# Packed hi/lo stationary operand for the gate-logit product, with a folding matrix in place of the transposes, and an earlier start of the RMS statistics

A Trainium2 kernel in raw Bass, reviewed for correctness before it was run.

## The reference

~~~python
import jax, jax.numpy as jnp
from jax import lax
import numpy as np
D_MODEL = 2048
BATCH = 1
SEQ = 512
DEPTH = 1
N_META = 16
CHUNK = 64
N_HEADS_A = 8
HEAD_DIM_K = 128
HEAD_DIM_V = 128
QK_DIM = N_HEADS_A * HEAD_DIM_K
V_DIM = N_HEADS_A * HEAD_DIM_V
CONV_K = 4
POOL_WINDOWS = (2, 4, 8, 16)
N_POOL_GROUPS = 4
POOL_GROUP_DIM = 256
POOL_DIM = N_POOL_GROUPS * POOL_GROUP_DIM
FFN_DIM = -(-(8 * D_MODEL) // (3 * 256)) * 256
RMS_EPS = 1e-6
L2_EPS = 1e-6
IN_SIZES = (QK_DIM, QK_DIM, V_DIM, V_DIM, N_HEADS_A, N_HEADS_A, POOL_DIM, D_MODEL, D_MODEL)
IN_DIM = QK_DIM * 2 + V_DIM * 2 + N_HEADS_A * 2 + POOL_DIM + D_MODEL * 2
kernel_name = 'hybrid_gated_deltanet_multiscale_pool_block'
def rms_norm(x, w):
    xf = x.astype(jnp.float32)
    y = xf * lax.rsqrt(jnp.mean(xf * xf, axis=-1, keepdims=True) + RMS_EPS)
    return (y * w.astype(jnp.float32)).astype(x.dtype)
def l2_norm(x):
    return x * lax.rsqrt(jnp.sum(x * x, axis=-1, keepdims=True) + L2_EPS)
def causal_dwconv(x, w):
    return lax.conv_general_dilated(
        x, w.astype(x.dtype)[:, None, :], window_strides=(1,), padding=[(CONV_K - 1, 0)],
        dimension_numbers=('NWC', 'WIO', 'NWC'), feature_group_count=x.shape[-1])
def gated_delta_rule_chunked(q, k, v, beta, g):
    B, T, H, DK = q.shape
    DV = v.shape[-1]
    N = T // CHUNK
    def to_chunks(a):
        return a.reshape(B, N, CHUNK, H, a.shape[-1]).transpose(0, 1, 3, 2, 4)
    qc = to_chunks(q * (DK ** -0.5))
    kc = to_chunks(k)
    vc = to_chunks(v)
    bc = beta.reshape(B, N, CHUNK, H).transpose(0, 1, 3, 2)
    gc = jnp.cumsum(g.reshape(B, N, CHUNK, H).transpose(0, 1, 3, 2), axis=-1)
    incl = jnp.tril(jnp.ones((CHUNK, CHUNK), dtype=bool))
    strict = jnp.tril(jnp.ones((CHUNK, CHUNK), dtype=bool), k=-1)
    diff = gc[..., :, None] - gc[..., None, :]
    decay = jnp.exp(jnp.where(incl, diff, -jnp.inf))
    kb = kc * bc[..., None]
    a_mat = jnp.where(strict, jnp.einsum('bnhid,bnhjd->bnhij', kb, kc) * decay, 0.0)
    eye = jnp.broadcast_to(jnp.eye(CHUNK, dtype=jnp.float32), a_mat.shape)
    t_mat = lax.linalg.triangular_solve(a_mat, eye, left_side=True, lower=True, unit_diagonal=True)
    u = jnp.einsum('bnhij,bnhjd->bnhid', t_mat, vc * bc[..., None])
    w = jnp.einsum('bnhij,bnhjd->bnhid', t_mat, kb * jnp.exp(gc)[..., None])
    qk = jnp.einsum('bnhid,bnhjd->bnhij', qc, kc) * decay
    q_dec = qc * jnp.exp(gc)[..., None]
    k_dec = kc * jnp.exp(gc[..., -1:] - gc)[..., None]
    g_last = jnp.exp(gc[..., -1])
    def step(state, inp):
        u_n, w_n, qk_n, qd_n, kd_n, gl_n = inp
        v_new = u_n - jnp.einsum('bhcd,bhde->bhce', w_n, state)
        o_n = jnp.einsum('bhcd,bhde->bhce', qd_n, state) + jnp.einsum('bhij,bhje->bhie', qk_n, v_new)
        state = state * gl_n[..., None, None] + jnp.einsum('bhcd,bhce->bhde', kd_n, v_new)
        return state, o_n
    xs = tuple(jnp.moveaxis(a, 1, 0) for a in (u, w, qk, q_dec, k_dec, g_last))
    s0 = jnp.zeros((B, H, DK, DV), jnp.float32)
    _, o = lax.scan(step, s0, xs)
    return o.transpose(1, 0, 3, 2, 4).reshape(B, T, H, DV)
def causal_multiscale_pool(p):
    B, L, _ = p.shape
    pg = p.reshape(B, L, N_POOL_GROUPS, POOL_GROUP_DIM)
    csum = jnp.cumsum(pg, axis=1)
    t = jnp.arange(L)
    outs = []
    for gi, win in enumerate(POOL_WINDOWS):
        cg = csum[:, :, gi]
        shifted = jnp.pad(cg[:, :L - win], ((0, 0), (win, 0), (0, 0)))
        count = jnp.minimum(t + 1, win).astype(jnp.float32)[None, :, None]
        outs.append((cg - shifted) / count - pg[:, :, gi])
    return jnp.stack(outs, axis=2)
def hybrid_mixer(hn, w_in, conv_w, a_log, dt_bias, o_norm_w, w_proj_a, pool_w, pool_scale, w_proj_b, w_out):
    B, L, _ = hn.shape
    dt = hn.dtype
    split_idx = np.cumsum(IN_SIZES)[:-1].tolist()
    proj = hn @ w_in
    q, k, v, z, b_logit, a_logit, p, gate_a, gate_b = jnp.split(proj, split_idx, axis=-1)
    qkv = jax.nn.silu(causal_dwconv(jnp.concatenate([q, k, v], axis=-1), conv_w)).astype(jnp.float32)
    q, k, v = jnp.split(qkv, [QK_DIM, 2 * QK_DIM], axis=-1)
    q = l2_norm(q.reshape(B, L, N_HEADS_A, HEAD_DIM_K))
    k = l2_norm(k.reshape(B, L, N_HEADS_A, HEAD_DIM_K))
    v = v.reshape(B, L, N_HEADS_A, HEAD_DIM_V)
    beta = jax.nn.sigmoid(b_logit.astype(jnp.float32))
    g = -jnp.exp(a_log.astype(jnp.float32)) * jax.nn.softplus(
        a_logit.astype(jnp.float32) + dt_bias.astype(jnp.float32))
    pad = (-N_META) % CHUNK
    padt = lambda a: jnp.pad(a, ((0, 0), (pad, 0)) + ((0, 0),) * (a.ndim - 2))
    o = gated_delta_rule_chunked(padt(q), padt(k), padt(v), padt(beta), padt(g))[:, pad:]
    zf = z.astype(jnp.float32).reshape(B, L, N_HEADS_A, HEAD_DIM_V)
    o = o * lax.rsqrt(jnp.mean(o * o, axis=-1, keepdims=True) + RMS_EPS) * o_norm_w.astype(jnp.float32) * jax.nn.silu(zf)
    y_a = o.reshape(B, L, V_DIM).astype(dt) @ w_proj_a
    pooled = causal_multiscale_pool(p.astype(jnp.float32))
    zb = jnp.einsum('blgc,gcd->blgd', pooled, pool_w.astype(jnp.float32)).reshape(B, L, POOL_DIM)
    zb = zb * pool_scale.astype(jnp.float32)
    y_b = zb.astype(dt) @ w_proj_b
    merged = jax.nn.sigmoid(gate_a) * y_a + jax.nn.sigmoid(gate_b) * y_b
    return merged @ w_out
def swiglu_ffn(hn, w_gate, w_up, w_down):
    return (jax.nn.silu(hn @ w_gate) * (hn @ w_up)) @ w_down
def setup_inputs(seed: int = 0) -> dict:
    key = jax.random.key(seed)
    ks = jax.random.split(key, 20)
    f32 = jnp.float32
    nrm = lambda k, shape, scale: jax.random.normal(k, shape, f32) * scale
    gain = lambda k, shape: 1.0 + 0.02 * jax.random.normal(k, shape, f32)
    dt_init = jnp.exp(jax.random.uniform(ks[5], (DEPTH, N_HEADS_A), f32, np.log(1e-3), np.log(1e-1)))
    return {
        'x': nrm(ks[0], (BATCH, SEQ, D_MODEL), 1.0),
        'meta_tokens': nrm(ks[1], (N_META, D_MODEL), 1.0),
        'norm_mix_w': gain(ks[2], (DEPTH, D_MODEL)),
        'w_in': nrm(ks[3], (DEPTH, D_MODEL, IN_DIM), D_MODEL ** -0.5),
        'conv_w': nrm(ks[4], (DEPTH, CONV_K, 2 * QK_DIM + V_DIM), CONV_K ** -0.5),
        'a_log': jnp.log(jax.random.uniform(ks[6], (DEPTH, N_HEADS_A), f32, 1.0, 16.0)),
        'dt_bias': dt_init + jnp.log(-jnp.expm1(-dt_init)),
        'o_norm_w': gain(ks[7], (DEPTH, HEAD_DIM_V)),
        'w_proj_a': nrm(ks[8], (DEPTH, V_DIM, D_MODEL), V_DIM ** -0.5),
        'pool_w': nrm(ks[9], (DEPTH, N_POOL_GROUPS, POOL_GROUP_DIM, POOL_GROUP_DIM), POOL_GROUP_DIM ** -0.5),
        'pool_scale': gain(ks[10], (DEPTH, POOL_DIM)),
        'w_proj_b': nrm(ks[11], (DEPTH, POOL_DIM, D_MODEL), POOL_DIM ** -0.5),
        'w_out': nrm(ks[12], (DEPTH, D_MODEL, D_MODEL), D_MODEL ** -0.5),
        'norm_ffn_w': gain(ks[13], (DEPTH, D_MODEL)),
        'w_ffn_gate': nrm(ks[14], (DEPTH, D_MODEL, FFN_DIM), D_MODEL ** -0.5),
        'w_ffn_up': nrm(ks[15], (DEPTH, D_MODEL, FFN_DIM), D_MODEL ** -0.5),
        'w_ffn_down': nrm(ks[16], (DEPTH, FFN_DIM, D_MODEL), FFN_DIM ** -0.5),
        'norm_final_w': gain(ks[17], (D_MODEL,)),
    }
def reference(x, meta_tokens, norm_mix_w, w_in, conv_w, a_log, dt_bias, o_norm_w, w_proj_a, pool_w,
              pool_scale, w_proj_b, w_out, norm_ffn_w, w_ffn_gate, w_ffn_up, w_ffn_down, norm_final_w):
    B = x.shape[0]
    meta = jnp.broadcast_to(meta_tokens.astype(x.dtype)[None], (B, N_META, D_MODEL))
    h = jnp.concatenate([meta, x], axis=1)
    for l in range(DEPTH):
        h = h + hybrid_mixer(rms_norm(h, norm_mix_w[l]), w_in[l], conv_w[l], a_log[l], dt_bias[l], o_norm_w[l],
                             w_proj_a[l], pool_w[l], pool_scale[l], w_proj_b[l], w_out[l])
        h = h + swiglu_ffn(rms_norm(h, norm_ffn_w[l]), w_ffn_gate[l], w_ffn_up[l], w_ffn_down[l])
    h = rms_norm(h, norm_final_w)
    return h[:, N_META:]
_drawn_inputs = setup_inputs
def setup_inputs(seed=0):
    import zlib
    import numpy as np
    out = dict(_drawn_inputs(seed))
    spreads = {}
    factors = {'norm_mix_w': 3.821,
     'o_norm_w': 27.66,
     'pool_scale': 22.708,
     'norm_ffn_w': 14.935,
     'norm_final_w': 7.997}
    for name, (base, spread) in spreads.items():
        noise = np.random.default_rng([zlib.crc32(name.encode()), seed]).standard_normal(out[name].shape)
        drawn = base * np.exp(spread * noise) if base else spread * noise
        out[name] = __import__('jax').numpy.asarray(drawn.astype(out[name].dtype))
    for name, factor in factors.items():
        out[name] = (out[name] * factor).astype(out[name].dtype)
    return out
~~~

## The kernel before

This version passed the check below.

Parts that the change does not touch are left out, as marked.

~~~python
from contextlib import ExitStack
import numpy as np
import concourse.bass as bass
from concourse import mybir
from concourse.alu_op_type import AluOpType as ALU
F32 = mybir.dt.float32
F32R = mybir.dt.float32r
ACT = mybir.ActivationFunctionType
AX = mybir.AxisListType
P = 128
META = 16
SEQ = 512
TOK = META + SEQ
HALF = TOK // 2
D = 2048
KT = D // P
HEADS = 8
QT, K_T, VT = 0, HEADS, 2 * HEADS
CONV = 4
POOL_GROUPS = 4
FFN = 5632
RMS_EPS = 1e-6
L2_EPS = 1e-6
NEG = -1e30
COL_K = HEADS * P
COL_Z = 3 * HEADS * P
COL_AB = COL_Z + HEADS * P
COL_P = COL_AB + 2 * HEADS
COL_GATES = COL_P + POOL_GROUPS * 2 * P
SLOTS = 4
CHUNK = 1024
UNIT = 256
BLOCK = 512
N_A = 3 * HEADS * P // UNIT
N_KV = 2 * HEADS * P // UNIT
N_BESIDE = 2
N_POOL = HEADS * P // UNIT
N_Z = HEADS * P // UNIT
N_GATES = 2 * D // UNIT
N_MERGE = D // UNIT
N_OUT = D // BLOCK
N_FFN = FFN // BLOCK
TT = SEQ // P
CH = SEQ // P
GH = 4
LEVELS = 7
META_LEVELS = 4
N_CONSTS = 19 + 6 * LEVELS
STEPS = 24
BODY_CHUNKS = N_GATES * 4 // CH
PIECE = 24 * BODY_CHUNKS // (2 * STEPS)
FREE = dict(a_copied=2, conv_done=2, qkv_ready=2, gate_freed=2, gates_stored=16, o_stored=1, p_copied=2,
            z_silu=2, z_y=2, z_lo=2, ya_gated=2, yb_gated=2, merged_sum=2, h1_ready=TT, h2_ready=TT,
            silu_ready=2, act_y=2, act_lo=2)
G_A = 0
G_GATES = G_A + N_A * 4
G_P = G_GATES + N_GATES * 4
G_Z = G_P + N_POOL * 4
G_MERGE = G_Z + N_Z * 4
G_OUT = G_MERGE + N_MERGE * 4
G_FFN = G_OUT + N_OUT * 8
G_END = G_FFN + N_FFN * 24
SEMAPHORES = """
rows_landed ab_landed small_landed poolw_landed scalew_landed
consts_built rows_turned vectors_ready vectors_more
x_squared x_rms_a x_rms x_diag x_turned x_weighted x_hi x_lo x_lo_v
h_squared h_summed
# ... lines 68 to 87 left out
def hybrid_block(nc, x, meta_tokens, norm_mix_w, w_in, conv_w, a_log, dt_bias, o_norm_w, w_proj_a, pool_w,
                 pool_scale, w_proj_b, w_out, norm_ffn_w, w_ffn_gate, w_ffn_up, w_ffn_down, norm_final_w, out):
    ctx = ExitStack()
    with ctx:
        S = {n: ctx.enter_context(nc.semaphore(n)) for n in SEMAPHORES}
        landed = [ctx.enter_context(nc.semaphore(f"weights_landed{i}")) for i in range(SLOTS)]
        x_landed = [ctx.enter_context(nc.semaphore(f"x_landed{i}")) for i in range(TT + 1)]
        gates_dram = nc.dram_tensor("gates_dram", [2 * D, SEQ], F32).ap()
# ... lines 96 to 132 left out
        B = [place(f"gdn{i}", [P, GH, P]) for i in range(14)]
        top[0] = tmp_at + 16 * SEQ * 4
        ext_at = top[0]
        gate_out = place("gate_out", [P, 2, SEQ])
        spare = place("spare", [P, 2, SEQ])
        poolw_at = top[0]
        top[0] += POOL_GROUPS * 2 * UNIT * 4
        XB = (B[3], B[13])
        mask_buf = (B[2], B[9])
        kept = B[10]
        xt = [place(f"xt{i}", [P, D], at=qkv_at + i * D * 4) for i in range(TT + 1)]
        x_junk = place("x_junk", [P, D], at=qkv_at + (TT + 1) * D * 4)
        rows_a = place("rows_a", [CONV * 3 * HEADS, P], at=qkv_at + (TT + 2) * D * 4)
        rows_b = place("rows_b", [2 * KT + HEADS + 1, P], at=qkv_at + (TT + 2) * D * 4 + 512)
        xy = [place(f"xy{i}", [P, 4, P], at=tmp_at + i * 2048) for i in range(4)]
        diag = [place(f"diag{i}", [P, P], at=ext_at + 4608 + 512 * i) for i in range(TT + 1)]
        conv_in = [place(f"conv_in{i}", [P, TOK + CONV - 1], at=tmp_at + 20480 + i * 2176) for i in range(2)]
        conv_acc = [place(f"conv_acc{i}", [P, TOK], at=tmp_at + 20480 + (2 + i) * 2176) for i in range(2)]
        ab_raw = place("ab_raw", [P, KT, 2 * HEADS], at=ext_at)
        ab_h = place("ab_h", [P, KT, 2 * HEADS], F32R, at=ext_at + 1024)
        ab_l = place("ab_l", [P, KT, 2 * HEADS], F32R, at=ext_at + 2048)
        lg = place("lg", [P, CH + 1, 2 * HEADS], at=ext_at + 3072)
        ab_t = [place(f"ab_t{i}", [P, CH + 1, HEADS], at=ext_at + 3392 + 192 * i) for i in range(4)]
        alog_b = place("alog_b", [P, HEADS], at=ext_at + 4224)
        dtb_b = place("dtb_b", [P, HEADS], at=ext_at + 4288)
        ab_cm = place("ab_cm", [2 * HEADS, SEQ], at=tmp_at)
        ab_cm_meta = place("ab_cm_meta", [2 * HEADS, HEADS, META], at=tmp_at + 2048)
        keep = place("keep", [P, LEVELS, P], at=poolw_at)
        strict = place("strict", [P, P], at=poolw_at + LEVELS * P * 4)
        meta_upper = place("meta_upper", [P, P], at=tmp_at + 29184)
        meta_block = place("meta_block", [P, P], at=tmp_at + 29184 + 512)
        meta_neg = place("meta_neg", [P, P], at=tmp_at + 29184 + 1024)
        meta_sel = place("meta_sel", [P, HEADS], at=tmp_at + 29184 + 1536)
        meta_u = place("meta_u", [P, HEADS, P], at=ext_at + 4096)
        (m_k, m_v, m_square, m_decay, m_kd, m_beta_v, m_x, m_t, m_nt, m_tt) = (B[i // 4][:, i % 4, :] for i in range(10))
        m_level, m_masks = B[3], B[4]
        o_hi = place("o_hi", [P, HEADS, SEQ], F32R, at=tmp_at)
        o_lo = place("o_lo", [P, HEADS, SEQ], F32R, at=tmp_at + HEADS * SEQ * 4)
        p_in = place("p_in", [P, HEADS, TOK], at=kv_at)
        pooled = place("pooled", [P, HEADS, SEQ], at=v_at)
        zt = place("zt", [P, 2, SEQ], at=ext_at)
        zy = place("zy", [P, 2, SEQ], at=ext_at + 4096)
        zb_hi = place("zb_hi", [P, HEADS, SEQ], F32R, at=kv_at)
        zb_lo = place("zb_lo", [P, HEADS, SEQ], F32R, at=v_at)
        poolw = place("poolw", [P, POOL_GROUPS, 2, UNIT], at=poolw_at)
# ... lines 178 to 196 left out
        PS = ctx.enter_context(nc.psum_tensor("psum", [P, 8, 512], F32))
# ... lines 198 to 245 left out
        def _(sp):
            def load_x(u, src, rows):
                sp.dma_start(xt[u][0:rows, :], src).then_inc(x_landed[u], 16)
            def load(g, g_static, src, k):
                if not (isinstance(g, int) and g < SLOTS):
                    sp.wait_ge(S["lo_ready"], g - (SLOTS - 1))
                s = slot(g_static)
                sp.dma_start(raw[s][:].rearrange("p (k n) -> p k n", k=k), src).then_inc(landed[s], 16)
            for name, count in FREE.items():
                sp.sem_inc(S[name], count)
# ... lines 256 to 264 left out
            for c in range(4):
                load(c, c, w_in_v[:, 4 * c:4 * c + 4, COL_K:COL_K + UNIT], 4)
            sp.dma_start(ab_raw[:, :, :], w_in_v[:, :, COL_AB:COL_AB + 2 * HEADS]).then_inc(S["ab_landed"], 16)
            sp.dma_start(alog_b[:, :], a_log[0].partition_broadcast(P)).then_inc(S["small_landed"], 16)
            sp.dma_start(dtb_b[:, :], dt_bias[0].partition_broadcast(P)).then_inc(S["small_landed"], 16)
# ... lines 270 to 276 left out
            with sp.Fori(0, N_POOL) as u:
                for c in range(4):
                    load(G_P + 4 * u + c, c, w_in_v[:, 4 * c:4 * c + 4, bass.ds(COL_P + UNIT * u, UNIT)], 4)
            sp.wait_ge(S["state_ready"], 2 * CH + 1)
            sp.dma_start(poolw[:, :, :, :], pool_w[0].rearrange("g (k p) d -> p g k d", p=P)).then_inc(S["poolw_landed"], 16)
            with sp.Fori(0, N_Z) as u:
# ... lines 283 to 285 left out
            def merge_unit(u, first):
# ... lines 287 to 294 left out
                sp.dma_start(gate_a[:, :, :], gates_v[:, bass.ds(2 * u, 2), :]).then_inc(S["gate_a_landed"], 16)
                sp.dma_start(gate_b[:, :, :], gates_v[:, bass.ds(KT + 2 * u, 2), :]).then_inc(S["gate_b_landed"], 16)
            merge_unit(0, True)
            with sp.Fori(1, N_MERGE) as u:
# ... lines 299 to 330 left out
            sp.dma_start(scalew[:, :], norm_final_w.partition_broadcast(P)).then_inc(S["scalew_landed"], 16)
            for t in range(TT):
                for i in range(2):
                    cols = slice(D // 2 * i, D // 2 * (i + 1))
                    sp.wait_ge(S["f_scaled"], 2 * t + i + 1)
                    sp.dma_start(out_v[:, t, cols], ot[t][:, cols]).then_inc(S["out_stored"], 16)
            sp.wait_ge(S["out_stored"], 16 * 2 * TT)
        @block.gpsimd
        def _(pool):
            built = [0]
            def const(ins):
                built[0] += 1
                ins.then_inc(S["consts_built"], 1)
                pool.wait_ge(S["consts_built"], built[0])
            const(pool.memset(ident[:], 0.0))
            const(pool.affine_select(out=ident[:], in_=ident[:], compare_op=ALU.not_equal, fill=1.0, base=0,
                                     pattern=[[-1, P]], channel_multiplier=1))
            const(pool.memset(minus_half[:], -0.5))
            def rms_of(u, rows, total, ready, count):
                pool.wait_ge(S[ready], count)
                pool.tensor_scalar(rms_a[0:rows, u:u + 1], total, 1.0 / D, RMS_EPS, ALU.mult, ALU.add) \
                    .then_inc(S["x_rms_a"], 1)
                pool.wait_ge(S["x_rms_a"], u + 1)
                pool.tensor_tensor(rms[0:rows, u:u + 1], rms_a[0:rows, u:u + 1], minus_half[0:rows, 0:1], ALU.pow) \
                    .then_inc(S["x_rms"], 1)
            def lo_quads(u, ybuf, cols, n):
                for q in range(2):
                    pool.wait_ge(S["x_hi"], 4 * u + q + 1)
                    pool.tensor_tensor(hn_lo[:, 4 * q:4 * q + 4, cols], ybuf[q][:, :, 0:n],
                                       hn_hi[:, 4 * q:4 * q + 4, cols].bitcast(F32), ALU.subtract) \
                        .then_inc(S["x_lo"], 1)
            def rms_of_x(u):
                rows = META if u == 0 else P
                rms_of(u, rows, ssq[0:rows, u:u + 1], "x_squared", u + 1)
            rms_of_x(0)
            rms_of_x(1)
            for u in range(TT + 1):
                if 2 <= u + 1 <= TT:
                    rms_of_x(u + 1)
                lo_quads(u, xy, x_tokens(u), META if u == 0 else P)
            const(pool.memset(ones[:], 1.0))
            const(pool.affine_select(out=upper[:], in_=ones[:], compare_op=ALU.is_ge, fill=0.0, base=0,
                                     pattern=[[1, P]], channel_multiplier=-1))
            const(pool.memset(cap[:], 0.0))
            const(pool.affine_select(out=cap[:], in_=cap[:], compare_op=ALU.is_ge, fill=NEG, base=0,
                                     pattern=[[1, P]], channel_multiplier=-1))
            for masks, first, row in ((levels, 0, 1), (keep, 1, 0)):
                const(pool.memset(masks[:], 0.0))
                for l in range(LEVELS):
                    s = 1 << l
                    n = P // (2 * s)
                    m = masks[:, l, :].rearrange("p (n w) -> p n w", w=2 * s)
                    const(pool.memset(m[:, :, s * first:s * (first + 1)], 1.0))
                    const(pool.affine_select(out=m, in_=m, compare_op=ALU.is_ge, fill=0.0, base=-s * row,
                                             pattern=[[-2 * s, n], [0, 2 * s]], channel_multiplier=1))
                    const(pool.affine_select(out=m, in_=m, compare_op=ALU.is_ge, fill=0.0, base=s * (row + 1) - 1,
                                             pattern=[[2 * s, n], [0, 2 * s]], channel_multiplier=-1))
# ... lines 388 to 422 left out
            def gdn_pool(n, hf, following):
# ... lines 424 to 434 left out
                def level_mask(l):
                    if l == 1:
                        pool.wait_ge(S["pt_ready"], v + 1)
                    elif l >= 2:
                        pool.wait_ge(S["x_ready"], LEVELS * v + l - 1)
                    pool.tensor_tensor(mask_buf[l % 2][:], over_heads(levels[:, l, :]), heads_of(beta_k), ALU.mult) \
                        .then_inc(S["mask_ready"], 1)
# ... lines 442 to 445 left out
                for l in range(LEVELS):
                    pool.wait_ge(S["z_ready"], (LEVELS + 1) * v + l + 1)
                    pool.tensor_tensor(kept[:], B[11][:], over_heads(keep[:, l, :]), ALU.mult).then_inc(S["z_kept"], 1)
                    if l + 2 < LEVELS:
# ... lines 450 to 460 left out
            gdn_pool(CH - 1, 1, None)
            pool.wait_ge(S["state_ready"], 2 * CH + 1)
            step = [0]
            def chained(ins):
# ... lines 465 to 496 left out
        def _(act):
            def split(g, g_static):
                s = slot(g_static)
                if isinstance(g, int):
                    act.wait_ge(landed[s], 16 * (g // SLOTS + 1))
                    if g >= SLOTS:
                        act.wait_ge(S["chunk_used"], g - (SLOTS - 1))
                else:
                    act.wait_ge(landed[s], 4 * (g - g_static % SLOTS) + 16)
                    act.wait_ge(S["chunk_used"], g - (SLOTS - 1))
                act.activation(whi[s][:], raw[s][:], ACT.Copy).then_inc(S["hi_ready"], 1)
            def square_tile(u):
                rows = META if u == 0 else P
                act.wait_ge(x_landed[u], 16)
                if u > 0:
                    act.wait_ge(S["x_squared"], u)
                act.activation(x_junk[0:rows, :], xt[u][0:rows, :], ACT.Square, accum_out=ssq[0:rows, u:u + 1]) \
                    .then_inc(S["x_squared"], 1)
            def hi_quads(u, ybuf, cols, n):
                for q in range(4):
                    act.wait_ge(S["x_weighted"], 4 * u + q + 1)
                    act.activation(hn_hi[:, 4 * q:4 * q + 4, cols], ybuf[q][:, :, 0:n], ACT.Copy).then_inc(S["x_hi"], 1)
            square_tile(0)
            square_tile(1)
            act.wait_ge(S["rows_turned"], 1)
            act.activation(vec_a[:], PS[:, 0, 0:CONV * 3 * HEADS], ACT.Copy).then_inc(S["vectors_ready"], 1)
            act.activation(vec_b[:], PS[:, 1, 0:2 * KT + HEADS + 1], ACT.Copy).then_inc(S["vectors_ready"], 1)
            for u in range(TT + 1):
                if 2 <= u + 1 <= TT:
                    square_tile(u + 1)
                hi_quads(u, xy, x_tokens(u), META if u == 0 else P)
                if u >= 2:
                    split(u - 2, u - 2)
            split(SLOTS - 1, SLOTS - 1)
            act.wait_ge(S["ab_landed"], 16)
            act.activation(ab_h[:], ab_raw[:], ACT.Copy).then_inc(S["ab_hi"], 1)
            def a_unit(u, q, beside=lambda c: None):
                for c in range(4):
                    beside(c)
                    if c == 3:
                        for m in range(2):
                            act.wait_ge(*unit_tile(m, "a_done", u, G_A + 4 * u + 3))
                            act.wait_ge(S["conv_done"], FREE["conv_done"] + 2 * u + m - 1)
                            act.activation(conv_in[m][:, CONV - 1:CONV - 1 + TOK].rearrange("p (a b) -> p a b", a=2),
                                           PS[:, 2 * m:2 * m + 2, 0:HALF], ACT.Copy).then_inc(S["a_copied"], 1)
                    split(G_A + 4 * u + c + 4, c)
                for m in range(2):
                    act.wait_ge(S["conv_done"], FREE["conv_done"] + 2 * u + m + 1)
                    act.activation(tile_of(qkv, first_tile(u, q) + m), conv_acc[m][:], ACT.Silu).then_inc(S["qkv_ready"], 1)
            a_unit(0, False)
            act.wait_ge(S["logits_copied"], 1)
            act.activation(b_all[:], lg[:, :, 0:HEADS], ACT.Sigmoid).then_inc(S["ab_act"], 1)
            act.wait_ge(S["small_landed"], 32)
            act.activation(alog_b[:], alog_b[:], ACT.Exp).then_inc(S["ab_act"], 1)
# ... lines 551 to 558 left out
            def meta_act():
# ... lines 560 to 567 left out
                for i in range(2):
                    act.activation(state[:, 4 * i:4 * i + 4, :], bank(4 + i), ACT.Copy).then_inc(S["meta_act"], 1)
                yield
            meta_steps = meta_act()
# ... lines 572 to 574 left out
            def gdn_act(n, hf):
# ... lines 576 to 597 left out
                yield
                act.wait_ge(S["x_ready"], LEVELS * v + 1)
                act.activation(B[1][:], bank(0), ACT.Copy).then_inc(S["v_copied"], 1)
                for _ in range(14):
                    yield
                act.wait_ge(S["vn_product"], v + 1)
                act.activation(B[10][:], bank(3), ACT.Copy).then_inc(S["vn_ready"], 1)
                yield
                act.wait_ge(S["o_ready"], v + 1)
# ... lines 607 to 611 left out
                act.wait_ge(S["o_turned"], v + 1)
                act.activation(qkv[:, h0:h0 + GH, bass.ds(META + P * n, P)], bank(2), ACT.Copy).then_inc(S["o_stored"], 1)
                yield
            def gate_unit(n, u):
# ... lines 616 to 634 left out
            with act.Fori(0, N_POOL) as u:
                for c in range(4):
                    if c == 3:
                        for m in range(2):
                            act.wait_ge(*unit_tile(m, "p_done", u, G_P + 4 * u + 3))
                            act.activation(p_in[:, bass.ds(2 * u + m, 1), :].rearrange("p o (a b) -> p (o a) b", a=2),
                                           PS[:, 4 + 2 * m:6 + 2 * m, 0:HALF], ACT.Copy).then_inc(S["p_copied"], 1)
                    split(G_P + 4 * u + c + 4, c)
            act.wait_ge(S["gates_stored"], FREE["gates_stored"] + 16 * N_GATES)
            def z_unit(u, beside):
                for c in range(4):
                    beside(c)
                    if c == 3:
# ... lines 648 to 651 left out
                        for m in range(2):
                            act.wait_ge(S["z_y"], FREE["z_y"] + 2 * u + m + 1)
                            act.activation(tile_of(o_hi, 2 * u + m), zy[:, m, :], ACT.Copy).then_inc(S["z_hi"], 1)
                    split(G_Z + 4 * u + c + 4, c)
            def zb_tiles(c):
                for i in range(2 * c, 2 * c + 2):
                    act.wait_ge(S["zb_y"], i + 1)
                    act.activation(zb_hi[:, i, :], zb_y[i % 2], ACT.Copy).then_inc(S["zb_hi"], 1)
            with act.Fori(0, N_Z - 1) as u:
                z_unit(u, lambda c: None)
            z_unit(N_Z - 1, zb_tiles)
            with act.Fori(0, N_MERGE) as u:
                for c in range(4):
                    if c == 3:
                        for m in range(2):
                            act.wait_ge(S["merged_sum"], FREE["merged_sum"] + 2 * u + m + 1)
                            act.activation(mg_hi[:, bass.ds(2 * u + m, 1), :].rearrange("p o t -> p (o t)"),
                                           mg[:, m, :], ACT.Copy, scale=0.5).then_inc(S["merged_hi"], 1)
                    split(G_MERGE + 4 * u + c + 4, c)
            with act.Fori(0, N_OUT - 1) as u:
# ... lines 672 to 729 left out
        def _(dve):
            def split(g, g_static):
                s = slot(g_static)
                dve.wait_ge(S["hi_ready"], g + 1)
                dve.tensor_tensor(wlo[s][:], raw[s][:], whi[s][:].bitcast(F32), ALU.subtract).then_inc(S["lo_ready"], 1)
            def diagonal(u, rows=P):
                dve.wait_ge(S["x_rms"], u + 1)
                dve.tensor_scalar(diag[u % (TT + 1)][0:rows, 0:rows], ident[0:rows, 0:rows], rms[0:rows, u:u + 1], None,
                                  ALU.mult).then_inc(S["x_diag"], 1)
            def weight_quads(u, ybuf, w, cols, n):
# ... lines 740 to 746 left out
                for q in range(2, 4):
                    dve.wait_ge(S["x_hi"], 4 * u + q + 1)
                    dve.tensor_tensor(hn_lo[:, 4 * q:4 * q + 4, cols], ybuf[q][:, :, 0:n],
                                      hn_hi[:, 4 * q:4 * q + 4, cols].bitcast(F32), ALU.subtract) \
                        .then_inc(S["x_lo_v"], 1)
            for m in range(2):
                dve.memset(conv_in[m][:, 0:CONV - 1], 0.0).then_inc(S["vectors_more"], 1)
            diagonal(0, META)
            diagonal(1)
            dve.wait_ge(S["vectors_ready"], 2)
            for u in range(TT + 1):
                if 2 <= u + 1 <= TT:
                    diagonal(u + 1)
                weight_quads(u, xy, nmix, x_tokens(u), META if u == 0 else P)
                if u >= 2:
                    split(u - 2, u - 2)
            split(SLOTS - 1, SLOTS - 1)
            dve.wait_ge(S["ab_hi"], 1)
            dve.tensor_tensor(ab_l[:], ab_raw[:], ab_h[:].bitcast(F32), ALU.subtract).then_inc(S["ab_lo"], 1)
            dve.wait_ge(S["ab_product"], 1)
            dve.tensor_copy(ab_cm_meta[:], PS[0:2 * HEADS, 4, 0:META].unsqueeze(1).broadcast_to([2 * HEADS, HEADS, META])) \
                .then_inc(S["ab_copied"], 1)
            dve.tensor_copy(ab_cm[:, 0:HALF - META], PS[0:2 * HEADS, 4, META:HALF]).then_inc(S["ab_copied"], 1)
            dve.tensor_copy(ab_cm[:, HALF - META:], PS[0:2 * HEADS, 5, 0:HALF]).then_inc(S["ab_copied"], 1)
            dve.wait_ge(S["vectors_more"], 2)
            def a_unit(u, q, beside=lambda c: None):
                for c in range(4):
                    beside(c)
                    if c == 3:
                        for m in range(2):
                            dve.wait_ge(S["a_copied"], FREE["a_copied"] + 2 * u + m + 1)
                            dve.wait_ge(S["qkv_ready"], FREE["qkv_ready"] + 2 * u + m - 1)
                            r = 2 * u + m
                            for j in range(CONV):
                                column = 3 * HEADS * j + first_tile(u, q) + m
                                tap = vec_a[:, column:column + 1] if isinstance(u, int) else vec_a[:, bass.ds(column, 1)]
                                src = conv_in[m][:, j:j + TOK]
                                if j == 0:
                                    ins = dve.tensor_scalar(conv_acc[m][:], src, tap, None, ALU.mult)
                                else:
                                    dve.wait_ge(S["conv_step"], 3 * r + j)
                                    ins = dve.scalar_tensor_tensor(conv_acc[m][:], src, tap, conv_acc[m][:],
# ... lines 789 to 812 left out
            def meta_dve():
                count = [0]
                def meta(ins):
                    count[0] += 1
                    ins.then_inc(S["meta_vec"], 1)
                    dve.wait_ge(S["meta_vec"], count[0])
                dve.wait_ge(S["consts_built"], N_CONSTS)
                dve.wait_ge(S["ab_vec"], 4)
                meta(dve.tensor_tensor(m_sel8, g_all[:, 0, :], meta_sel[:], ALU.mult))
# ... lines 822 to 862 left out
            def gdn_dve(n, hf):
# ... lines 864 to 907 left out
                dve.wait_ge(S["z_masked"], v + 1)
                dve.tensor_tensor(B[11][:], B[11][:], over_heads(ident[:]), ALU.add).then_inc(S["z_ready"], 1)
                dve.wait_ge(S["n_turned"], v + 1)
                dve.wait_ge(S["mask_ready"], LEVELS * v + 1)
                dve.tensor_tensor(XB[0][:], bank(0), mask_buf[0][:], ALU.mult).then_inc(S["x_ready"], 1)
                yield
                for l in range(LEVELS):
                    if l < LEVELS - 1:
                        dve.wait_ge(S["v_copied"], v + 1)
                        dve.wait_ge(S["vx_product"], (LEVELS - 1) * v + l + 1)
                        v_even = blocks_of(B[1][:], l, 0)
                        dve.tensor_tensor(v_even, v_even, blocks_of(bank(2), l, 0), ALU.subtract).then_inc(S["v_ready"], 1)
                        dve.wait_ge(S["v_ready"], (LEVELS - 1) * v + l + 1)
                        dve.wait_ge(S["mask_ready"], LEVELS * v + l + 2)
                        if l >= 1:
                            dve.wait_ge(S["z_product"], LEVELS * v + l)
                        dve.tensor_tensor(XB[(l + 1) % 2][:], B[1][:], mask_buf[(l + 1) % 2][:], ALU.mult) \
                            .then_inc(S["x_ready"], 1)
                        yield
                    dve.wait_ge(S["z_kept"], LEVELS * v + l + 1)
                    dve.wait_ge(S["z_product"], LEVELS * v + l + 1)
                    dve.tensor_tensor(B[11][:], kept[:], bank(1), ALU.subtract).then_inc(S["z_ready"], 1)
                    yield
                yield
# ... lines 932 to 962 left out
            def z_unit(u, beside):
                for c in range(4):
                    beside(c)
                    if c == 3:
# ... lines 967 to 973 left out
                        for m in range(2):
                            dve.wait_ge(S["z_hi"], 2 * u + m + 1)
                            dve.tensor_tensor(tile_of(o_lo, 2 * u + m), zy[:, m, :],
                                              tile_of(o_hi, 2 * u + m).bitcast(F32), ALU.subtract).then_inc(S["z_lo"], 1)
                    split(G_Z + 4 * u + c + 4, c)
            def zb_tiles(c):
# ... lines 980 to 991 left out
            with dve.Fori(0, N_MERGE) as u:
                for c in range(4):
# ... lines 994 to 999 left out
                    if c == 3:
# ... lines 1001 to 1006 left out
                        for m in range(2):
                            dve.wait_ge(S["merged_hi"], 2 * u + m + 1)
                            one = bass.ds(2 * u + m, 1)
                            dve.scalar_tensor_tensor(mg_lo[:, one, :].rearrange("p o t -> p (o t)"), mg[:, m, :], 0.5,
                                                     mg_hi[:, one, :].rearrange("p o t -> p (o t)").bitcast(F32),
                                                     ALU.mult, ALU.subtract).then_inc(S["merged_lo"], 1)
                    split(G_MERGE + 4 * u + c + 4, c)
            def add_residual(u, t):
# ... lines 1015 to 1097 left out
        def _(pe):
            def turn_quads(u, src, rows):
                pe.wait_ge(S["x_diag"], u + 1)
                for q in range(4):
# ... lines 1102 to 1111 left out
            def first_unit(g, halves, outs, done, last_tiles, beside=lambda c: None, between=lambda: None):
                for i in range(2):
# ... lines 1114 to 1116 left out
                    for c in range(4):
# ... lines 1118 to 1132 left out
                        else:
                            beside(c)
            def chunk_products(g, g_static, j, n_chunks, moving, outs, done, freed, used=True):
                s = slot(g_static)
                pe.wait_ge(S["lo_ready"], g + 1)
# ... lines 1138 to 1157 left out
            def token_chunk(g, g_static, k0, n_k, lhs_of, banks, done, freed):
# ... lines 1159 to 1172 left out
                ins.then_inc(S["chunk_used"], 1)
            pe.wait_ge(S["consts_built"], 2)
            pe.wait_ge(S["rows_landed"], 80)
            na, nb = CONV * 3 * HEADS, 2 * KT + HEADS + 1
            pe.transpose(PS[:, 0, 0:na], rows_a[:, :], ident[0:na, 0:na])
            pe.transpose(PS[:, 1, 0:nb], rows_b[:, :], ident[0:nb, 0:nb]).then_inc(S["rows_turned"], 1)
            turn_quads(0, xt[0], META)
            for t in range(TT - 1):
                turn_quads(t + 1, xt[t + 1], P)
            pe.wait_ge(S["vectors_ready"], 2)
            def hn_halves(kt):
                return tuple([b[:, kt, HALF * i:HALF * (i + 1)] for i in range(2)] for b in (hn_hi, hn_lo))
            def hn_real(kt):
                return [hn_hi[:, kt, META:]], [hn_lo[:, kt, META:]]
            def half_banks(m):
                return [PS[:, 2 * m + i, 0:HALF] for i in range(2)]
            def ab_products():
                pe.wait_ge(S["ab_lo"], 1)
                for k in range(KT):
                    hi, lo = hn_halves(k)
                    for j, (w, mv) in enumerate(((ab_h, hi), (ab_h, lo), (ab_l, hi))):
                        for i in range(2):
                            ins = pe.matmul(PS[0:2 * HEADS, 4 + i, 0:HALF], w[:, k, :], mv[i], start=k == 0 and j == 0,
                                            stop=k == KT - 1 and j == 2)
                ins.then_inc(S["ab_product"], 1)
            first_unit(G_A, hn_halves, half_banks, "a_done", (2, TT),
                       lambda c: turn_quads(TT, xt[TT], P) if c == 0 else None, ab_products)
            pe.wait_ge(S["ab_copied"], 3)
            pe.transpose(PS[:, 6, 0:2 * HEADS], ab_cm_meta[:].rearrange("p h t -> p (h t)"), ident[0:2 * HEADS, 0:2 * HEADS])
            for t in range(1, CH + 1):
                ins = pe.transpose(PS[:, 6, 2 * HEADS * t:2 * HEADS * (t + 1)], ab_cm[:, P * (t - 1):P * t],
                                   ident[0:2 * HEADS, 0:2 * HEADS])
            ins.then_inc(S["ab_done"], 1)
            def a_chunk(u, c):
                return chunk_products(G_A + 4 * u + c, c, c, 4, hn_halves, half_banks, "a_done",
                                      lambda m: pe.wait_ge(S["a_copied"], FREE["a_copied"] + 2 * u + m - 1))
            with pe.Fori(1, N_A - N_BESIDE) as u:
                for c in range(4):
                    run(a_chunk(u, c))
            def meta_pe():
                pe.wait_ge(S["meta_staged"], 2)
                pe.transpose(PS[:, 7, 0:P], m_k, ident[:]).then_inc(S["meta_pe"], 1)
                pe.transpose(PS[:, 4, 0:P], m_v, ident[:])
                pe.matmul(PS[:, 6, 0:P], m_k, m_k, start=True, stop=True).then_inc(S["meta_pe"], 1)
                yield
                pe.wait_ge(S["meta_vec"], 2)
                pe.matmul(PS[:, 5, 0:P], m_g.broadcast_to([P, P]), meta_upper[:], start=True, stop=True)
                pe.matmul(PS[:, 5, P:P + 1], meta_upper[:], m_g, start=True, stop=True)
                pe.matmul(PS[:, 5, P + 1:P + 2], meta_block[:], m_g, start=True, stop=True).then_inc(S["meta_pe"], 1)
                yield
                pe.wait_ge(S["meta_pool"], 2)
                pe.transpose(PS[:, 6, 0:P], m_level[:, 0, :], ident[:]).then_inc(S["meta_pe"], 1)
                yield
                pe.wait_ge(S["meta_vec"], 17)
                pe.transpose(PS[:, 7, 0:P], m_x, ident[:]).then_inc(S["meta_pe"], 1)
                yield
                for l in range(1, META_LEVELS):
                    pe.wait_ge(S["meta_pool"], l + 2)
                    pe.wait_ge(S["meta_vec"], 15 + 3 * l)
                    pe.matmul(PS[:, 6, 0:P], m_level[:, l, :], m_t, start=True, stop=True).then_inc(S["meta_pe"], 1)
                    yield
                    pe.wait_ge(S["meta_vec"], 17 + 3 * l)
                    pe.matmul(PS[:, 4, 0:P], m_tt, m_x, start=True, stop=True).then_inc(S["meta_pe"], 1)
                    pe.matmul(PS[:, 7, 0:P], m_x, m_tt, start=True, stop=True).then_inc(S["meta_pe"], 1)
                    yield
                pe.wait_ge(S["meta_vec"], 16 + 3 * META_LEVELS)
                pe.matmul(PS[:, 6, 0:P], m_tt, m_beta_v, start=True, stop=True).then_inc(S["meta_pe"], 1)
                yield
                pe.wait_ge(S["meta_vec"], 17 + 3 * META_LEVELS)
# ... lines 1242 to 1252 left out
            def gdn_pe(n, hf):
# ... lines 1254 to 1268 left out
                pe.matmul(PS[:, 4, 0:8], upper[:], gcur[hf], start=True, stop=True)
                pe.matmul(PS[:, 4, 8:16], ones[:], gcur[hf], start=True, stop=True).then_inc(S["gates_summed"], 1)
                yield
                pe.wait_ge(S["g_differenced"], v + 1)
# ... lines 1273 to 1293 left out
                for l in range(LEVELS):
                    x = XB[l % 2]
                    pe.wait_ge(S["x_ready"], LEVELS * v + l + 1)
                    pe.wait_ge(S["z_ready"], (LEVELS + 1) * v + l + 1)
                    if l < LEVELS - 1:
                        for i in range(GH):
# ... lines 1300 to 1306 left out
                    yield
                pe.wait_ge(S["z_ready"], (LEVELS + 1) * (v + 1))
                pe.wait_ge(S["rhs_ready"], GH * v + GH)
                pe.wait_ge(S["pt_ready"], v + 1)
# ... lines 1311 to 1353 left out
            def z_unit(u):
                for c in range(4):
                    run(chunk_products(G_Z + 4 * u + c, c, c, 4, hn_real, lambda m: [PS[:, m, :]],
                                       "z_done", lambda m: pe.wait_ge(S["z_silu"], FREE["z_silu"] + 2 * u + m - 1)))
            pe.wait_ge(S["o_stored"], FREE["o_stored"] + 2 * CH)
            pe.wait_ge(S["state_ready"], 2 * CH + 1)
            with pe.Fori(0, N_Z - 1) as u:
                z_unit(u)
# ... lines 1362 to 1441 left out
_INS = ["x", "meta_tokens", "norm_mix_w", "w_in", "conv_w", "a_log", "dt_bias", "o_norm_w", "w_proj_a", "pool_w",
        "pool_scale", "w_proj_b", "w_out", "norm_ffn_w", "w_ffn_gate", "w_ffn_up", "w_ffn_down", "norm_final_w"]
def kernel(**inputs):
# ... lines 1445 to 1448 left out
    for name in _INS:
        a = np.ascontiguousarray(inputs[name])
        arrays[f"in_{name}"] = a
        args.append(nc.dram_tensor(f"in_{name}", a.shape, mybir.dt.from_np(a.dtype), kind="ExternalInput").ap())
    res = nc.dram_tensor("result", (1, SEQ, D), F32, kind="ExternalOutput").ap()
# ... lines 1454 to 1456 left out
~~~

## The change

The beta and decay logits are computed with the high and low halves of their weights side by side as one 32-column stationary operand, so each k-tile needs two moving passes instead of three. The 32 resulting rows are turned token-major and summed in pairs by one matmul per token tile against a small constant `both`, two stacked identities, which replaces the plain transposes. The squares and RMS values of the x tiles also run one tile further ahead, so that the normalisation does not wait on them.

~~~diff
--- before.py
+++ after.py
@@ -44,9 +44,9 @@
 CH = SEQ // P
 GH = 4
 LEVELS = 7
 META_LEVELS = 4
-N_CONSTS = 19 + 6 * LEVELS
+N_CONSTS = 20 + 6 * LEVELS
 STEPS = 24
 BODY_CHUNKS = N_GATES * 4 // CH
 PIECE = 24 * BODY_CHUNKS // (2 * STEPS)
 FREE = dict(a_copied=2, conv_done=2, qkv_ready=2, gate_freed=2, gates_stored=16, o_stored=1, p_copied=2,
@@ -148,16 +148,17 @@
         diag = [place(f"diag{i}", [P, P], at=ext_at + 4608 + 512 * i) for i in range(TT + 1)]
         conv_in = [place(f"conv_in{i}", [P, TOK + CONV - 1], at=tmp_at + 20480 + i * 2176) for i in range(2)]
         conv_acc = [place(f"conv_acc{i}", [P, TOK], at=tmp_at + 20480 + (2 + i) * 2176) for i in range(2)]
         ab_raw = place("ab_raw", [P, KT, 2 * HEADS], at=ext_at)
-        ab_h = place("ab_h", [P, KT, 2 * HEADS], F32R, at=ext_at + 1024)
-        ab_l = place("ab_l", [P, KT, 2 * HEADS], F32R, at=ext_at + 2048)
+        ab_hl = place("ab_hl", [P, KT, 2, 2 * HEADS], F32R, at=ext_at + 1024)
+        ab_h, ab_l = ab_hl[:, :, 0, :], ab_hl[:, :, 1, :]
         lg = place("lg", [P, CH + 1, 2 * HEADS], at=ext_at + 3072)
         ab_t = [place(f"ab_t{i}", [P, CH + 1, HEADS], at=ext_at + 3392 + 192 * i) for i in range(4)]
         alog_b = place("alog_b", [P, HEADS], at=ext_at + 4224)
         dtb_b = place("dtb_b", [P, HEADS], at=ext_at + 4288)
-        ab_cm = place("ab_cm", [2 * HEADS, SEQ], at=tmp_at)
-        ab_cm_meta = place("ab_cm_meta", [2 * HEADS, HEADS, META], at=tmp_at + 2048)
+        ab_cm = place("ab_cm", [4 * HEADS, SEQ], at=tmp_at)
+        ab_cm_meta = place("ab_cm_meta", [4 * HEADS, HEADS, META], at=tmp_at + 2048)
+        both = place("both", [4 * HEADS, 2 * HEADS], at=tmp_at + 2048 + 512)
         keep = place("keep", [P, LEVELS, P], at=poolw_at)
         strict = place("strict", [P, P], at=poolw_at + LEVELS * P * 4)
         meta_upper = place("meta_upper", [P, P], at=tmp_at + 29184)
         meta_block = place("meta_block", [P, P], at=tmp_at + 29184 + 512)
@@ -345,8 +346,10 @@
             const(pool.memset(ident[:], 0.0))
             const(pool.affine_select(out=ident[:], in_=ident[:], compare_op=ALU.not_equal, fill=1.0, base=0,
                                      pattern=[[-1, P]], channel_multiplier=1))
             const(pool.memset(minus_half[:], -0.5))
+            const(pool.tensor_tensor(both[:], ident[0:4 * HEADS, 0:2 * HEADS], ident[0:4 * HEADS, 2 * HEADS:4 * HEADS],
+                                     ALU.add))
             def rms_of(u, rows, total, ready, count):
                 pool.wait_ge(S[ready], count)
                 pool.tensor_scalar(rms_a[0:rows, u:u + 1], total, 1.0 / D, RMS_EPS, ALU.mult, ALU.add) \
                     .then_inc(S["x_rms_a"], 1)
@@ -361,13 +364,13 @@
                         .then_inc(S["x_lo"], 1)
             def rms_of_x(u):
                 rows = META if u == 0 else P
                 rms_of(u, rows, ssq[0:rows, u:u + 1], "x_squared", u + 1)
-            rms_of_x(0)
-            rms_of_x(1)
+            for u in range(3):
+                rms_of_x(u)
             for u in range(TT + 1):
-                if 2 <= u + 1 <= TT:
-                    rms_of_x(u + 1)
+                if 3 <= u + 2 <= TT:
+                    rms_of_x(u + 2)
                 lo_quads(u, xy, x_tokens(u), META if u == 0 else P)
             const(pool.memset(ones[:], 1.0))
             const(pool.affine_select(out=upper[:], in_=ones[:], compare_op=ALU.is_ge, fill=0.0, base=0,
                                      pattern=[[1, P]], channel_multiplier=-1))
@@ -515,22 +518,22 @@
             def hi_quads(u, ybuf, cols, n):
                 for q in range(4):
                     act.wait_ge(S["x_weighted"], 4 * u + q + 1)
                     act.activation(hn_hi[:, 4 * q:4 * q + 4, cols], ybuf[q][:, :, 0:n], ACT.Copy).then_inc(S["x_hi"], 1)
-            square_tile(0)
-            square_tile(1)
+            for u in range(3):
+                square_tile(u)
             act.wait_ge(S["rows_turned"], 1)
             act.activation(vec_a[:], PS[:, 0, 0:CONV * 3 * HEADS], ACT.Copy).then_inc(S["vectors_ready"], 1)
             act.activation(vec_b[:], PS[:, 1, 0:2 * KT + HEADS + 1], ACT.Copy).then_inc(S["vectors_ready"], 1)
             for u in range(TT + 1):
-                if 2 <= u + 1 <= TT:
-                    square_tile(u + 1)
+                if 3 <= u + 2 <= TT:
+                    square_tile(u + 2)
                 hi_quads(u, xy, x_tokens(u), META if u == 0 else P)
                 if u >= 2:
                     split(u - 2, u - 2)
             split(SLOTS - 1, SLOTS - 1)
             act.wait_ge(S["ab_landed"], 16)
-            act.activation(ab_h[:], ab_raw[:], ACT.Copy).then_inc(S["ab_hi"], 1)
+            act.activation(ab_h, ab_raw[:], ACT.Copy).then_inc(S["ab_hi"], 1)
             def a_unit(u, q, beside=lambda c: None):
                 for c in range(4):
                     beside(c)
                     if c == 3:
@@ -761,14 +764,14 @@
                 if u >= 2:
                     split(u - 2, u - 2)
             split(SLOTS - 1, SLOTS - 1)
             dve.wait_ge(S["ab_hi"], 1)
-            dve.tensor_tensor(ab_l[:], ab_raw[:], ab_h[:].bitcast(F32), ALU.subtract).then_inc(S["ab_lo"], 1)
+            dve.tensor_tensor(ab_l, ab_raw[:], ab_h.bitcast(F32), ALU.subtract).then_inc(S["ab_lo"], 1)
             dve.wait_ge(S["ab_product"], 1)
-            dve.tensor_copy(ab_cm_meta[:], PS[0:2 * HEADS, 4, 0:META].unsqueeze(1).broadcast_to([2 * HEADS, HEADS, META])) \
+            dve.tensor_copy(ab_cm_meta[:], PS[0:4 * HEADS, 4, 0:META].unsqueeze(1).broadcast_to([4 * HEADS, HEADS, META])) \
                 .then_inc(S["ab_copied"], 1)
-            dve.tensor_copy(ab_cm[:, 0:HALF - META], PS[0:2 * HEADS, 4, META:HALF]).then_inc(S["ab_copied"], 1)
-            dve.tensor_copy(ab_cm[:, HALF - META:], PS[0:2 * HEADS, 5, 0:HALF]).then_inc(S["ab_copied"], 1)
+            dve.tensor_copy(ab_cm[:, 0:HALF - META], PS[0:4 * HEADS, 4, META:HALF]).then_inc(S["ab_copied"], 1)
+            dve.tensor_copy(ab_cm[:, HALF - META:], PS[0:4 * HEADS, 5, 0:HALF]).then_inc(S["ab_copied"], 1)
             dve.wait_ge(S["vectors_more"], 2)
             def a_unit(u, q, beside=lambda c: None):
                 for c in range(4):
                     beside(c)
@@ -1189,20 +1192,21 @@
             def ab_products():
                 pe.wait_ge(S["ab_lo"], 1)
                 for k in range(KT):
                     hi, lo = hn_halves(k)
-                    for j, (w, mv) in enumerate(((ab_h, hi), (ab_h, lo), (ab_l, hi))):
+                    w = ab_hl[:, k, :, :].rearrange("p a c -> p (a c)")
+                    for j, mv in enumerate((hi, lo)):
                         for i in range(2):
-                            ins = pe.matmul(PS[0:2 * HEADS, 4 + i, 0:HALF], w[:, k, :], mv[i], start=k == 0 and j == 0,
-                                            stop=k == KT - 1 and j == 2)
+                            ins = pe.matmul(PS[0:4 * HEADS, 4 + i, 0:HALF], w, mv[i], start=k == 0 and j == 0,
+                                            stop=k == KT - 1 and j == 1)
                 ins.then_inc(S["ab_product"], 1)
             first_unit(G_A, hn_halves, half_banks, "a_done", (2, TT),
                        lambda c: turn_quads(TT, xt[TT], P) if c == 0 else None, ab_products)
             pe.wait_ge(S["ab_copied"], 3)
-            pe.transpose(PS[:, 6, 0:2 * HEADS], ab_cm_meta[:].rearrange("p h t -> p (h t)"), ident[0:2 * HEADS, 0:2 * HEADS])
-            for t in range(1, CH + 1):
-                ins = pe.transpose(PS[:, 6, 2 * HEADS * t:2 * HEADS * (t + 1)], ab_cm[:, P * (t - 1):P * t],
-                                   ident[0:2 * HEADS, 0:2 * HEADS])
+            pe.wait_ge(S["consts_built"], 4)
+            for t in range(CH + 1):
+                src = ab_cm_meta[:].rearrange("p h t -> p (h t)") if t == 0 else ab_cm[:, P * (t - 1):P * t]
+                ins = pe.matmul(PS[:, 6, 2 * HEADS * t:2 * HEADS * (t + 1)], src, both[:], start=True, stop=True)
             ins.then_inc(S["ab_done"], 1)
             def a_chunk(u, c):
                 return chunk_products(G_A + 4 * u + c, c, c, 4, hn_halves, half_banks, "a_done",
                                       lambda m: pe.wait_ge(S["a_copied"], FREE["a_copied"] + 2 * u + m - 1))
~~~

## The check

The check is the build for the chip, then a run in the instruction-level simulator with its race detector on. The run must end, and the outputs must be finite and agree with the reference within bounds. The ways it can end:

A. it passes
B. a data race: two accesses to the same memory (SBUF, PSUM or DRAM) that nothing orders, a PSUM bank conflict among them
C. a semaphore race: a wait that different increments can meet, or an increment or clear that is not ordered with a wait and can change what the wait sees
D. deadlock or hang: instructions wait on each other for ever, whether the build finds the cycle, the simulator stops, or the run times out
E. NaN or inf turns up in an output or on the way
F. wrong values: finite, but they differ from the reference by more than the check allows
G. a read of memory that was never written or still holds another tile's data, or an access out of bounds
H. the build refuses the kernel: no space, an operand or instruction that the hardware rules do not allow, or a check of the builder such as low-precision accumulation
I. the chip stops the program with an error

## The review, before the run

**Packed operand.** `ab_hl` takes 16·2·16·4 = 2048 bytes from `ext_at + 1024` and ends where `lg` starts at 3072. Merging `a c` is contiguous for fixed k. The strided views `ab_h` and `ab_l` match `ab_raw` in shape, and `ab_h.bitcast(F32)` keeps the element size. PE waits for `ab_lo`, which follows `ab_hi`. Safe.

**Banks 4 and 5.** Rows 0–15 hold h·(hi+lo) and rows 16–31 hold l·(hi+lo). `start` is set once per bank at k = 0, j = 0, and `stop` now sits at j = 1. Going from 16 to 32 rows stays inside one 32-partition quadrant, so by the Trainium skill's PSUM page the zero region is unchanged. Safe.

**Fold matmul.** `src` [32,128] against `both` [32,16] gives [128,16] in bank 6. The five outputs use disjoint columns, each a complete group. Adding `ident[0:32, 0:16]` and `ident[0:32, 16:32]` gives the right matrix at the moment it is built. The extra l·lo term only improves accuracy.

**Semaphores.** `both` is the fourth constant, and `pe.wait_ge(S["consts_built"], 4)` matches. The earlier wait for 2 still means `ident`. `N_CONSTS` rises by one. `ab_copied` still gets three increments.

**Look-ahead.** Tiles 0, 1, 2 run first; u = 1 and u = 2 then give tiles 3 and 4, and u = 3 fails `u + 2 <= TT`. ACT and Pool agree, each with five tiles. `x_junk` is serialised by `S["x_squared"]`. `xt` and `diag` have five buffers, so nothing is reused early. No cycle is visible.

**Placement of `both`: the least trusted line.** `both = place("both", [4 * HEADS, 2 * HEADS], at=tmp_at + 2048 + 512)` covers bytes 2560–2623 of the tmp area on partitions 0–31. The neighbours `ab_cm` and `ab_cm_meta` (2048–2559) do not overlap it. However, `xy` is `place(f"xy{i}", [P, 4, P], at=tmp_at + i * 2048)`, so `xy[1]` covers 2048–4095. `both` is exactly `xy[1][0:32, 1, 0:16]`.

The lifetimes collide:
- Pool builds `both` once, before `rms_of_x(0)`.
- DVE's `weight_quads(u, xy, ...)` then fills all four `xy` buffers for u = 0…4. Even the 16-column META tile writes floats 0–15 of each 128-float row, which are these bytes.
- PE reads `both` only after `ab_copied >= 3`, behind all of that work.

`ab_cm` and `ab_cm_meta` may share this scratch because they are written after `xy` is dead. `both` is written before `xy` is live. Nothing rebuilds it.

**Race or wrong value?** Pool waits for its own `consts_built` increment before the first `x_rms`, and DVE's `diagonal` waits for `x_rms`, so Pool's write is ordered before DVE's. DVE's last `xy` write precedes PE's read through `x_weighted`, `x_hi` and later `ab_copied`. Later writers of this part of `B[1]`, such as `m_beta_v`, need beta and therefore `ab_done`. Every access is ordered, every byte has been written, and the detector has nothing to report. PE simply multiplies by normalised activations.

**Size of the error.** The logits have standard deviation about 3.8 and so do the entries of `both`. Sixteen significant products give about 4·3.8·3.8 ≈ 58, unrelated to the true logits. Beta saturates and the decays are arbitrary, so branch A is wrong for every head and token.

**Finite or not.** Logits near ±200 would overflow a plain ln(1+exp(x)). The four `ab_t` temporaries and the `ab_vec` count of 4 suggest a form using −|x|, which stays finite. g is then ≤ 0, the decay exponents are capped by `cap`, and the output is finite but wrong. The softplus lines are not visible, so E keeps some weight.

Chances: A 3%, B 4%, C 1%, D 2%, E 11%, F 76%, G 1%, H 2%, I 0%.

Forecast: F

## The result

The version read memory that it had not written, or went out of bounds.

~~~text
RuntimeError: Attempt to read data for sbuf tensor both_127 (id: 84) accessed memory that's potentially conflicting with
  - xy1_104 (line 102, 
~~~

## The repair

A later version passed the same check. Against the failing version:

~~~diff
--- before.py
+++ after.py
@@ -151,19 +151,19 @@
         ab_raw = place("ab_raw", [P, KT, 2 * HEADS], at=ext_at)
         ab_hl = place("ab_hl", [P, KT, 2, 2 * HEADS], F32R, at=ext_at + 1024)
         ab_h, ab_l = ab_hl[:, :, 0, :], ab_hl[:, :, 1, :]
         lg = place("lg", [P, CH + 1, 2 * HEADS], at=ext_at + 3072)
         ab_t = [place(f"ab_t{i}", [P, CH + 1, HEADS], at=ext_at + 3392 + 192 * i) for i in range(4)]
         alog_b = place("alog_b", [P, HEADS], at=ext_at + 4224)
         dtb_b = place("dtb_b", [P, HEADS], at=ext_at + 4288)
         ab_cm = place("ab_cm", [4 * HEADS, SEQ], at=tmp_at)
         ab_cm_meta = place("ab_cm_meta", [4 * HEADS, HEADS, META], at=tmp_at + 2048)
-        both = place("both", [4 * HEADS, 2 * HEADS], at=tmp_at + 2048 + 512)
+        both = place("both", [4 * HEADS, 2 * HEADS], at=poolw_at + (LEVELS + 1) * P * 4)
         keep = place("keep", [P, LEVELS, P], at=poolw_at)
         strict = place("strict", [P, P], at=poolw_at + LEVELS * P * 4)
         meta_upper = place("meta_upper", [P, P], at=tmp_at + 29184)
         meta_block = place("meta_block", [P, P], at=tmp_at + 29184 + 512)
         meta_neg = place("meta_neg", [P, P], at=tmp_at + 29184 + 1024)
         meta_sel = place("meta_sel", [P, HEADS], at=tmp_at + 29184 + 1536)
         meta_u = place("meta_u", [P, HEADS, P], at=ext_at + 4096)
         (m_k, m_v, m_square, m_decay, m_kd, m_beta_v, m_x, m_t, m_nt, m_tt) = (B[i // 4][:, i % 4, :] for i in range(10))
         m_level, m_masks = B[3], B[4]
~~~

## Why

**The fault.** One placement line causes it: `both = place("both", [4 * HEADS, 2 * HEADS], at=tmp_at + 2048 + 512)`. The tensor has 16 floats per row, so it covers bytes 2560 to 2623 of the tmp area on partitions 0 to 31. The normalisation buffers sit in the same area: `xy = [place(f"xy{i}", [P, 4, P], at=tmp_at + i * 2048) for i in range(4)]`. Each `xy` buffer is 4·128·4 = 2048 bytes per partition, so `xy1` covers 2048 to 4095. On those partitions `both` is the slice `[:, 1, 0:16]` of `xy1`.

**The order of events.**
- Pool writes `both` as its fourth constant, before any `rms_of_x`. Its `const` helper waits for that increment.
- `rms_of_x(0)` then leads to `x_rms`. DVE's `diagonal` waits for `x_rms` and stands before `weight_quads(u, xy, ...)` in DVE's program.
- The x tiles then pass through `xy`. ACT reads `ybuf[q][:, :, 0:n]` after `x_weighted`. Even the META tile, with n = 16, uses floats 0 to 15 of every 128-float row, which includes the bytes of `both`.
- The three `ab_copied` increments come after that whole loop in DVE's program. PE waits for `S["ab_copied"], 3` and only then passes `both[:]` to the fold matmul.

So the bytes were last written through `xy1` and are then read through `both`. The message fits this: a read "for sbuf tensor both_127" reached memory "potentially conflicting with" `xy1_104`. The fold matmul is the only read of `both` in the code. As far as the printed code shows, every write and read is ordered by semaphores and program order, and the run reported no race before it stopped. The fault lies in the lifetimes: the constant is written before the scratch is in use and needed after it.

`ab_cm` and `ab_cm_meta` also lie over `xy`, in `xy0` and the first 512 bytes of `xy1`. They are safe because they are both written and read after `xy` is finished.

**The repair.** It changes one line: `both` moves to `poolw_at + (LEVELS + 1) * P * 4`, which is `poolw_at + 4096`. `keep` covers bytes 0 to 3583 there and `strict` covers 3584 to 4095. `both` takes 4096 to 4159 of the 8192 bytes reserved for `poolw`. The DMA that fills `poolw` waits for `S["state_ready"], 2 * CH + 1`, after the recurrence that uses the logits. No printed write falls on `both` between its build and its last read. This is a cure: the value that Pool built is the value PE reads.

The packed `ab_hl`, the two-pass product, the fold matmul, the new wait for 4, `N_CONSTS` and the RMS look-ahead all stay in the repaired version, which passed. None of them had to change. Building `both` after the last use of `xy` should be another cure, given matching waits (not run).

**Not settled.** The message is cut off after "line 102,". It does not show which `xy1` write, if any, it names (line 102 is left out of the listing), which instruction made the read, or whether further conflicts were listed. The run stopped at the read, so how wrong the output would have been is not shown.

## On a chip

It would do harm: by the semaphore order in the code, the fold matrix is overwritten on every run, so PE would multiply by normalised activations and beta and the decays would be computed from meaningless logits. This rests on the code's addresses and order; no chip run is shown.

## The review in hindsight

The review found the cause: the placement line, the overlap with `xy[1][0:32, 1, 0:16]`, and the build before and the read after the use of `xy`. It chose F all the same and gave G 1%.

The step that went wrong is "Every access is ordered, every byte has been written, and the detector has nothing to report." Its claim about order agrees with the printed code. Its second part asks whether the bytes had been written by anyone. It assumed without checking that the simulator would let a read through one tensor pass over bytes last written through another.

Case G in the check's own list includes memory that "still holds another tile's data". `both` and `xy1` come from separate `place` calls, so the fold matmul's read of `both[:]` met that wording exactly. The check stops at that read, before any folded logit is formed, so the careful estimate of the error and the question of finite or not could not decide the letter.

## What to carry to other kernels

When a new constant goes into shared scratch, write down its byte range and its whole lifetime, from build to last read, and compare both with every other name placed on that range. A neighbour that uses the same scratch safely proves nothing, because it may be written only after the earlier user is finished. Semaphores that order every access do not protect a value that is built before another tensor takes the bytes. In this run the simulator refused such a read as conflicting with another tensor, before any wrong value reached the output.
